# A change to a kernel

A Trainium2 kernel in raw Bass. Each change is traced through the code before it is run; then its result is given, and at the end why.

## The inputs

From the reference program:

~~~python
D_MODEL = 1024
BATCH = 1
SEQ = 512
DEPTH = 2
GRID_W = 64
CTX_LEN = 256
D_MIX = D_MODEL
D_RWKV = D_MIX // 4
RWKV_HEAD_DIM = 64
RWKV_HEADS = D_RWKV // RWKV_HEAD_DIM
DECAY_LORA = 64
ICL_LORA = 64
D_CONV = D_MIX // 4
CONV_WIDTH = 3
D_ATTN = D_MIX // 2
DIFF_HEAD_DIM = 64
DIFF_V_DIM = 2 * DIFF_HEAD_DIM
DIFF_HEADS = D_ATTN // DIFF_V_DIM
Q_BLOCK = 128
ROPE_THETA = 10000.0
ROPE_AXIS_DIM = DIFF_HEAD_DIM // 2
NORM_EPS = 1e-6
RWKV_GN_EPS = 64e-5
IN_SPLITS = (D_RWKV, D_RWKV, D_RWKV, DECAY_LORA, DECAY_LORA, ICL_LORA, ICL_LORA, D_RWKV,
             D_CONV, D_CONV, D_CONV, D_CONV,
             D_ATTN, D_ATTN, D_ATTN, D_ATTN)
D_IN = 4 * D_RWKV + 2 * DECAY_LORA + 2 * ICL_LORA + 4 * D_CONV + 4 * D_ATTN
CHUNK = 64
N_LEFT_CHUNKS = 8
BAND = (N_LEFT_CHUNKS + 1) * CHUNK
HEAD_DIM = 64
N_HEADS_A = 8
N_HEADS_B = 8
A_W = N_HEADS_A * HEAD_DIM
B_W = N_HEADS_B * HEAD_DIM
MIX_W = A_W + B_W
REL_CLIP = 256
LRU_WIDTH = D_MODEL
LRU_BLOCKS = 4
CONV_WIDTH_2 = 4
def setup_inputs(seed=0):
    out = dict(first_inputs(seed))
    for name, value in second_inputs(seed + 1).items():
        if name != "x":
            out[name + "_2"] = value
    return out
def setup_inputs(seed=0):
    import zlib
    import numpy as np
    out = dict(_drawn_inputs(seed))
    spreads = {}
    factors = {'rwkv_w_up': 5.761,
     'rwkv_ln_g': 3.906,
     'rwkv_ln_b': 30.235,
     'diff_subln_g': 2.734,
     'rg_b_a_2': 58.555,
     'rg_b_i_2': 27.394}
    for name, (base, spread) in spreads.items():
        noise = np.random.default_rng([zlib.crc32(name.encode()), seed]).standard_normal(out[name].shape)
        drawn = base * np.exp(spread * noise) if base else spread * noise
        out[name] = __import__('jax').numpy.asarray(drawn.astype(out[name].dtype))
    for name, factor in factors.items():
        out[name] = (out[name] * factor).astype(out[name].dtype)
    return out
~~~

## The kernel

This version passes the check below. Parts that the changes do not touch are left out, as marked.

~~~python
import math
from contextlib import ExitStack
import numpy as np
import concourse.bass as bass
from concourse import mybir
ALU = mybir.AluOpType
ACT = mybir.ActivationFunctionType
AXX = mybir.AxisListType.X
F32 = mybir.dt.float32
F32R = mybir.dt.float32r
P = 128
D = 1024
NB = D // P
SEQ, CTX = 512, 256
TOK = SEQ + CTX
NT = TOK // P
# ... lines 17 to 25 left out
C_AQ, C_AK, C_AV, C_AZ = 2304, 2816, 3328, 3840
# ... lines 27 to 31 left out
    at, out = start, {}
# ... lines 33 to 36 left out
LROW, LROWS = row_table(LAYER_VECS)
# ... lines 38 to 51 left out
        before = t[:, None] < s[None, :] if d == 0 else t[:, None] > s[None, :]
# ... lines 53 to 72 left out
def build_program(nc, t, out):
    with ExitStack() as ctx:
        base = (nc.sbuf_base + 63) // 64 * 64
        here = [base]
        def place(name, shape, dt=F32, at=None):
            size = int(np.prod(shape[1:])) * 4
            off = here[0] if at is None else at
            if at is None:
                here[0] += (size + 63) // 64 * 64
            return nc.alloc_sbuf_tensor_at(name, [int(x) for x in shape], dt, offset=off)
        xT = place("xT", [P, NB, TOK])
        at_h = here[0]
        hhi = place("hhi", [P, NB, TOK], F32R)
        hlo = place("hlo", [P, NB, TOK], F32R)
        wraw = place("wraw", [P, 2, 8, P])
        at_whi1 = here[0] + 8 * P * 4
        whi = place("whi", [P, 2, 8, P], F32R)
        at_wlo1 = here[0] + 8 * P * 4
        wlo = place("wlo", [P, 2, 8, P], F32R)
        const = place("const", [P, NCONST])
        VC = place("VC", [P, 3, P])
# ... lines 94 to 96 left out
        sm = place("sm", [P, 64])
        epsc = place("epsc", [P, 3])
        ltmp = place("ltmp", [P, 8, 8])
        at_mix = here[0]
        mix = place("mix", [P, NB, TOK])
        at_a = here[0]
        arena_size = nc.sbuf_usable_end - at_a
        def arena(name, shape, dt=F32, off=0):
            size = int(np.prod(shape[1:])) * 4
            assert off + size <= arena_size, (name, off + size, arena_size)
            return place(name, shape, dt, at=at_a + off)
        def arena2(name, shape, dt=F32, off=0):
            size = int(np.prod(shape[1:])) * 4
            assert off + size <= 2 * NB * TOK * 4, (name, off + size)
            return place(name, shape, dt, at=at_h + off)
        K1 = 1024
        def kview(w):
            return w.rearrange("(k p) n -> p k n", p=P)
        def cc(name):
            a, n = CONST_AT[name]
            return const[:, a:a + n]
        ident, headones, ones, ident2 = cc("ident"), cc("headones"), cc("ones"), cc("ident2")
        PW = [ctx.enter_context(nc.psum_tensor(f"PW{i}", [P, 1024], F32)) for i in range(4)]
        def bank(i):
            return PW[i // 2][:, (i % 2) * 512:(i % 2) * 512 + 512]
        sems = {}
        def S(name):
            if name not in sems:
                sems[name] = ctx.enter_context(nc.semaphore(name))
            return sems[name]
        totals = {}
        class Signal:
            def __init__(self, name, total):
                self.sem, self.base = S(name), totals.get(name, 0)
                totals[name] = self.base + total
            def at(self, n):
                return self.base + n
# ... lines 134 to 147 left out
        def plain(name, w, col, nblk, ntok, rhs, evac):
            v = kview(w)
            body = [(v, 0, 8, col + P * j, 2 * P, j, True, True) for j in range(2)]
            return add_stage(name, body, nblk // 2, ntok, rhs, [("act", evac)] * 2)
# ... lines 152 to 176 left out
        def hi_part(act, i, st, u, desc):
            g = i * st["U"] + (st["g0"] + u)
            slot = u % 2
            act.wait_ge(S(f"w_landed{slot}"), (i * (st["U"] // 2) + (st["g0"] // 2 + u // 2)) * 16 + 16)
            wait_pos(act, S("w_used"), g - 1)
            kb = desc[2]
            act.activation(whi[:, slot, 0:kb, :], wraw[:, slot, 0:kb, :], ACT.Copy).then_inc(S("w_hi"), 1)
        def lo_part(dve, i, st, u, desc):
            g = i * st["U"] + (st["g0"] + u)
            slot = u % 2
            dve.wait_ge(S("w_hi"), g + 1)
            kb = desc[2]
            dve.tensor_tensor(wlo[:, slot, 0:kb, :], wraw[:, slot, 0:kb, :], whi[:, slot, 0:kb, :].bitcast(F32),
                              ALU.subtract).then_inc(S("w_split"), 1)
# ... lines 191 to 227 left out
        phases = []
        def phase(name, **engines):
            phases.append(engines)
        def to(dest, func=ACT.Copy, ntok=None):
            def ev(eng, i, o, acc):
                n = acc.shape[1]
                d = dest[:, bass.ds(i * 2 + o, 1), 0:n].rearrange("p a n -> p (a n)")
                return eng.activation(d, acc, func)
            return ev
# ... lines 237 to 251 left out
            def rows(i, at, ap, n):
                load(VR[at:at + n, i, :], ap)
# ... lines 254 to 286 left out
        def load_mod(eng, g):
            src = kview(t["mod_w"][g // 6])[:, :, (g % 6) * 512:(g % 6) * 512 + 512]
            eng.dma_start(mslots[g % MSLOTS][:, :, :], src).then_inc(S(f"mod_landed{g % MSLOTS}"), 16)
        N_INPUTS = 2 + 12 * DEPTH + 9 + DEPTH
        def pe_inputs(pe):
# ... lines 292 to 320 left out
        def dve_inputs(dve):
# ... lines 322 to 348 left out
            E, A, Q, R, Z = (ltmp[:, i, :] for i in range(5))
# ... lines 350 to 366 left out
            dve.drain()
            dve.tensor_tensor(R, R, Z, ALU.add)
            dve.drain()
            dve.tensor_scalar(scl[:, 6, 0:8], R, 8.0, None, ALU.mult)
# ... lines 371 to 376 stand in the diff
            for g in range(MSLOTS):
                load_mod(act, g)
            act.wait_ge(S("c_cols"), 1)
            act.activation(cs[:, :, 0], bank(6)[:, 496:504], ACT.Silu)
# ... lines 381 to 389 left out
            act.activation(sm[:, 4:8], sm[:, 0:4], ACT.Exp).then_inc(S("lam_exps"), 1)
            act.activation(ltmp[:, 1, :], VC[:, 2, B2ROW["lam"]:B2ROW["lam"] + 8], ACT.Abs)
            act.drain()
            act.activation(ltmp[:, 0, :], ltmp[:, 1, :], ACT.Exp, scale=-1.0).then_inc(S("lam_exps"), 1)
# ... lines 394 to 400 stand in the diff
            def engine(which, stage, after):
                def run(e):
                    for part in before:
                        if which in part:
                            part[which](e)
                    for st in sts:
                        stage(e, st)
                    if after:
                        after(e)
                return run
# ... lines 411 to 431 left out
        def squares_beside(name, m, place_at, make_stage):
# ... lines 433 to 435 left out
            def ev(eng, i, o, acc):
                w = acc.shape[1]
                if not isinstance(i, int) or i > 0:
                    eng.wait_ge(added.sem, i * 2 + (added.base + o - 1))
                eng.activation(ring[:, o, 0:w], acc, ACT.Square)
                d = m[:, bass.ds(i * 2 + o, 1), 0:w].rearrange("p a n -> p (a n)")
                return eng.activation(d, acc, ACT.Copy)
            st = make_stage(ev)
            def add(eng, i, o):
# ... lines 445 to 449 left out
            def zero(v):
# ... lines 451 to 457 left out
        def post_norm(name, m, total, ntok, gcol):
            segs = SEGS[ntok]
            _, root, rstd, tmp = norm_buffers("post" + name)
            summed, rooted, xnew = (Signal(f"post_{n_}", c) for n_, c in (("summed", 1), ("rooted", 1), ("x", NB)))
# ... lines 462 to 470 left out
            def dve(v):
                v.wait_ge(rooted.sem, rooted.at(1))
                for b in range(NB):
# ... lines 474 to 476 left out
                    if b:
                        v.tensor_tensor(xT[:, b - 1, 0:ntok], xT[:, b - 1, 0:ntok], tmp[:, (b - 1) % 2, 0:ntok], ALU.add) \
                         .then_inc(xnew.sem, 1)
                    v.drain()
                v.tensor_tensor(xT[:, NB - 1, 0:ntok], xT[:, NB - 1, 0:ntok], tmp[:, (NB - 1) % 2, 0:ntok], ALU.add) \
# ... lines 482 to 489 stand in the diff
                Signal(f"pre_{n_}", c) for n_, c in (("squares", NB), ("summed", NB), ("rooted", 1),
                                                     ("scaled", NB), ("rounded", NB), ("low", NB)))
            def act(a):
                a.preload_act_table_set("natural_log_exp_and_others")
                for b in range(NB):
                    if xnew:
                        a.wait_ge(xnew.sem, xnew.at(b + 1))
                    if b >= 2:
                        a.wait_ge(summed.sem, summed.at(b - 1))
                    a.activation(sq[:, b % 2, 0:ntok], xT[:, b, 0:ntok], ACT.Square).then_inc(made.sem, 1)
                a.wait_ge(summed.sem, summed.at(NB))
                inverse_root(a, rstd[:, 0:ntok], root[:, 0:ntok], PW[3][:, 0:ntok], D, epsc[:, 0:1]) \
                    .then_inc(rooted.sem, 1)
# ... lines 503 to 509 stand in the diff
                    e.wait_ge(made.sem, made.at(b + 1))
                    for s0, s1 in segs:
                        ins = e.matmul(PW[3][:, s0:s1], ones, sq[:, b % 2, s0:s1], start=b == 0, stop=b == NB - 1)
                    ins.then_inc(summed.sem, 1)
            def dve(v):
# ... lines 515 to 522 stand in the diff
                    if b >= 2:
                        v.drain()
                    for s, (s0, s1) in enumerate(segs):
                        ins = v.scalar_tensor_tensor(out=tmp[:, b % 2, s0:s1], in0=xT[:, b, s0:s1], scalar=gcol(b, s),
# ... lines 527 to 531 left out
            return dict(pe=pe, act=act, dve=dve, ready=lambda k: (low_done.sem, low_done.at(k + 1)))
        def split_mix(ntok):
            hr, low_done = Signal("mix_rounded", NB), Signal("mix_low", NB)
            def act(a):
                for b in range(NB):
                    a.activation(hhi[:, b, 0:ntok], mix[:, b, 0:ntok], ACT.Copy).then_inc(hr.sem, 1)
            def dve(v):
                for b in range(NB):
                    v.wait_ge(hr.sem, hr.at(b + 1))
                    v.tensor_tensor(hlo[:, b, 0:ntok], mix[:, b, 0:ntok], hhi[:, b, 0:ntok].bitcast(F32),
                                    ALU.subtract).then_inc(low_done.sem, 1)
            return dict(act=act, dve=dve, ready=lambda k: (low_done.sem, low_done.at(k + 1)))
# ... lines 544 to 575 left out
        def attention(l, full):
# ... lines 577 to 581 left out
            vtok = arena(f"avt{l}", [P, NT, 512], off=36 * K1)
            vch = arena(f"avc{l}", [P, 4, TOK], off=48 * K1)
            AT = arena(f"aAT{l}", [P, NT, 512], off=48 * K1)
            prob = [arena(f"apr{l}", [P, 2, TOK], off=60 * K1),
# ... lines 586 to 589 left out
            vtu, vts = Signal("v_turned", NT), Signal("v_tokens", NT)
            def pe_v(e):
                e.wait_ge(S("evac_done0"), (vs["o0"] + 4) // 2)
                e.wait_ge(S("evac_done1"), (vs["o0"] + 4) // 2)
                for T in range(NT):
                    if T >= 2:
                        e.wait_ge(vts.sem, vts.at(T - 1))
                    for h in range(4):
                        ins = e.transpose(bank(4 + T % 2)[:, h * P:(h + 1) * P], vch[:, h, T * P:(T + 1) * P], ident)
                    ins.then_inc(vtu.sem, 1)
            def act_v(a):
                for T in range(NT):
                    a.wait_ge(vtu.sem, vtu.at(T + 1))
                    a.activation(vtok[:, T, :], bank(4 + T % 2), ACT.Copy).then_inc(vts.sem, 1)
# ... lines 604 to 614 left out
            qs = plain(f"aq{l}", w_in, C_AQ, 4, n, (hhi, hlo), to(q))
            ks = plain(f"ak{l}", w_in, C_AK, 4, TOK, (hhi, hlo), to(k))
            zs = plain(f"az{l}", w_in, C_AZ, 4, n, (hhi, hlo), to(z, ACT.Silu))
# ... lines 618 to 744 left out
        def rwkv(l, full):
# ... lines 746 to 760 left out
            AR = arena2(f"AR{l}", [P, 2, 2, 3, P], off=24 * K1)
            BK = arena2(f"BK{l}", [P, 2, 2, 4, P], off=30 * K1)
# ... lines 763 to 766 left out
            X = arena(f"X{l}", [P, 8, CH], off=60 * K1)
# ... lines 768 to 889 left out
                    a.activation(BK[:, d, :, 0, :], cum[:, d, :, s], ACT.Exp, scale=-1.0).then_inc(sem["exps"], 1)
# ... lines 891 to 908 left out
            def pool_batch(g, j):
                for d in range(2):
                    s = tiles(j)[d]
                    A, R = AR[:, d, :, 0, :], AR[:, d, :, 1 + j % 2, :]
# ... lines 913 to 920 left out
                    g.wait_ge(sem["exps"], value("exps", j, d + 1))
# ... lines 922 to 959 left out
                        v.wait_ge(sem["T"], value("T", j, 2 * lv + d + 1))
# ... lines 961 to 1025 left out
            def units(d):
                for hp in range(2):
                    for e_ in range(2):
                        for pi in range(2):
                            yield hp, e_, pi, 4 * d + 2 * hp + e_, slice(64 * e_, 64 * e_ + 64), slice(64 * pi, 64 * pi + 64)
# ... lines 1031 to 1064 left out
                    ins.then_inc(sem["T"], 1)
# ... lines 1066 to 1078 left out
                        ins.then_inc(sem["T"], 1)
# ... lines 1080 to 1146 left out
            def dve_scan(v):
                v.memset(ST[:], 0.0)
                v.drain()
                for j in range(NBATCH):
                    dve_batch(v, j)
# ... lines 1152 to 1226 left out
        phase_of = {}
        before = []
        in_arena = lambda name, shape, off: arena(name, shape, off=48 * K1 + off)
        for l in range(DEPTH):
# ... lines 1231 to 1236 left out
            m = arena(f"m{l}", [P, NB, TOK], off=24 * K1)
            st, total, zero = squares_beside(f"{l}", m, in_arena,
                                             lambda ev: plain(f"wout{l}", t["w_out"][l], 0, 8, n, (hhi, hlo), ev))
            stream_phase(st, before=[zero, split_mix(n)])
            before = [post_norm(f"{l}", m, total, n, v(2))]
# ... lines 1242 to 1454 stand in the diff
            assert at_mix + 2 * FB * SEQ * 4 <= nc.sbuf_usable_end
            gb = place(f"gb{l}", [P, 2, SEQ], at=at_mix + 2 * FB * SEQ * 4)
            wg, wu, wd = (kview(t[n_][l]) for n_ in ("ffn_w_gate_2", "ffn_w_up_2", "ffn_w_down_2"))
            def ev_gate(eng, i, o, acc):
                eng.wait_ge(S("evac_done1"), i + evac_base(st_gu))
# ... lines 1460 to 1462 left out
            def ev_up(eng, i, o, acc):
                eng.wait_ge(S("evac_done0"), i + (evac_base(st_gu) + 1))
                eng.tensor_tensor(gb[:, 1, :], gb[:, 0, :], acc, ALU.mult)
                eng.drain()
                hi = fhi[:, bass.ds(i, 1), :].rearrange("p a n -> p (a n)")
                eng.tensor_copy(hi, gb[:, 1, :])
                eng.drain()
                lo = flo[:, bass.ds(i, 1), :].rearrange("p a n -> p (a n)")
                return eng.tensor_tensor(lo, gb[:, 1, :], hi.bitcast(F32), ALU.subtract)
            body = [(wg, 0, 8, 0, P, 0, True, True), (wu, 0, 8, 0, P, 1, True, True)]
# ... lines 1473 to 1475 left out
            body = []
# ... lines 1477 to 1480 left out
            st, total, zero = squares_beside(f"f{l}", m, in_arena2, lambda ev: add_stage(
# ... lines 1482 to 1484 left out
        def recurrent(before):
# ... lines 1486 to 1495 left out
            col = lambda name, i: VC[:, 2, B2ROW[name] + i:B2ROW[name] + i + 1]
# ... lines 1497 to 1501 left out
            def dve_conv(v):
# ... lines 1503 to 1515 left out
                for b in range(NB):
# ... lines 1517 to 1519 left out
                    A, TH, U, MU, I = (wk[:, i, :] for i in range(5))
# ... lines 1521 to 1535 left out
            def pe_g(e):
                e.wait_ge(S("rg_w"), 32)
                for b in range(NB):
                    n_, ob = b // 2, b % 2
                    e.wait_ge(xcr, n_ + 1)
# ... lines 1541 to 1547 left out
            def act_g(a):
# ... lines 1549 to 1552 left out
                for b in range(NB):
                    wk = WK[:, b % 2]
                    A, TH, U, MU, I, Rr = (wk[:, i, :] for i in range(6))
# ... lines 1556 to 1561 left out
                    a.activation(A, Rr, ACT.Exp, scale=scl[:, 6, 8 + b:9 + b])
                    a.activation(TH, Rr, ACT.Tanh, scale=scl[:, 6, b:b + 1]).then_inc(ga, 1)
                    if b:
                        root(b - 1)
# ... lines 1566 to 1577 stand in the diff
        st, total, zero = squares_beside("b21", m1, in_arena, lambda ev: plain("wout3", t["rg_w_out_2"][0], 0, 8, SEQ,
                                                                               (hhi, hlo), ev))
        stream_phase(st, before=[zero, split_mix(SEQ)])
        last = ffn(1, post_norm("mix1", m1, total, SEQ, b2("mix_post", 8)))
# ... lines 1582 to 1590 left out
        def dve_out(v):
            for T in range(4):
                v.wait_ge(S("out_turned"), T + 1)
                v.tensor_copy(otok[:, T, :], PW[T % 2][:, :]).then_inc(S("out_rows"), 1)
        def sp_out(sp):
            for T in range(4):
                sp.wait_ge(S("out_rows"), T + 1)
                sp.dma_start(out[0, T * P:(T + 1) * P, :], otok[:, T, :]).then_inc(S("out_stored"), 16)
            sp.wait_ge(S("out_stored"), 64)
        phase("output", sp=sp_out, pe=pe_out, dve=dve_out)
        def run(eng, which):
            for i, ph in enumerate(phases):
                if which in ph:
                    ph[which](eng)
                eng.drain().then_inc(S("phase_end"), 1)
                eng.wait_ge(S("phase_end"), 3 * (i + 1))
# ... lines 1607 to 1647 left out
~~~

## The check

Each version is built for the chip and then run in the instruction-level simulator with its race detector on. The run must end, and the outputs must be finite and agree with the reference within bounds. A version can fail by a data race, a semaphore race, a deadlock, NaN or inf, wrong values, a read of memory that it has not written, or a refusal by the build. The simulator fills memory that was never written with NaN and refuses most reads of bytes that still belong to an earlier tile.

## Change 1, to the kernel above

~~~diff
--- before.py
+++ after.py
@@ -371,6 +371,7 @@
             dve.tensor_scalar(scl[:, 6, 8:16], R, -8.0, None, ALU.mult)
             dve.wait_ge(S("mod_turned"), 1)
             dve_scales(dve)
+            dve.wait_ge(S("rev_stored"), 16)
             lo_part(dve, 0, stages[0], 0, stages[0]["body"][0])
         def act_inputs(act):
             act.wait_ge(S("first_inputs"), 48)
@@ -394,7 +395,18 @@
             for g in range(MFIRST, MGROUPS):
                 mod_rows(g)
             hi_part(act, 0, stages[0], 0, stages[0]["body"][0])
-        phase("inputs", sp=sp_inputs, pe=pe_inputs, dve=dve_inputs, act=act_inputs)
+        LR = SEQ + 127
+        revd = nc.dram_tensor("rel_bias_reversed", (8, P, LR), F32, kind="Internal").ap()
+        rb = arena("rel_rows", [8, 513], off=65 * K1)
+        rev = arena("rel_reversed", [8, LR + 1], off=68 * K1)
+        def pool_inputs(pool):
+            pool.dma_start(rb[:, :], t["attn_rel_bias_2"][0]).then_inc(S("rel_bias"), 16)
+            pool.wait_ge(S("rel_bias"), 16)
+            pool.tensor_copy(rev[:, 255:LR], rb[:, 512:512 - (LR - 255):-1])
+            pool.tensor_copy(rev[:, 0:255], rb[:, 512:513].to_broadcast([8, 255]))
+            pool.drain()
+            pool.dma_start(revd, rev[:, 0:LR].unsqueeze(1).to_broadcast([8, P, LR])).then_inc(S("rev_stored"), 16)
+        phase("inputs", sp=sp_inputs, pe=pe_inputs, dve=dve_inputs, act=act_inputs, pool=pool_inputs)
         def stream_phase(*sts, before=(), pe=None, dve=None, act=None):
             if before and "ready" in before[-1]:
                 sts[0]["ready"] = before[-1]["ready"]
@@ -482,8 +494,9 @@
                  .then_inc(xnew.sem, 1)
                 v.drain()
             return dict(pe=pe, act=act, dve=dve, xnew=xnew)
-        def pre_norm(name, ntok, gcol, shift, xnew=None):
+        def pre_norm(name, ntok, gcol, shift, xnew=None, into=None):
             segs = SEGS[ntok]
+            to_hi, to_lo = into or (hhi, hlo)
             ns = len(segs)
             sq, root, rstd, tmp = norm_buffers("pre" + name)
             made, summed, rooted, scaled, rounded, low_done = (
@@ -503,7 +516,7 @@
                 for b in range(NB):
                     a.wait_ge(scaled.sem, scaled.at(b + 1))
                     for s, (s0, s1) in enumerate(segs):
-                        ins = a.activation(hhi[:, b, s0:s1], tmp[:, b % 2, s0:s1], ACT.Identity, bias=shift(b, s))
+                        ins = a.activation(to_hi[:, b, s0:s1], tmp[:, b % 2, s0:s1], ACT.Identity, bias=shift(b, s))
                     ins.then_inc(rounded.sem, 1)
             def pe(e):
                 for b in range(NB):
@@ -515,8 +528,8 @@
                 def low(b):
                     v.wait_ge(rounded.sem, rounded.at(b + 1))
                     for s, (s0, s1) in enumerate(segs):
-                        ins = v.scalar_tensor_tensor(out=hlo[:, b, s0:s1], in0=tmp[:, b % 2, s0:s1], scalar=shift(b, s),
-                                                     in1=hhi[:, b, s0:s1].bitcast(F32), op0=ALU.add, op1=ALU.subtract)
+                        ins = v.scalar_tensor_tensor(out=to_lo[:, b, s0:s1], in0=tmp[:, b % 2, s0:s1], scalar=shift(b, s),
+                                                     in1=to_hi[:, b, s0:s1].bitcast(F32), op0=ALU.add, op1=ALU.subtract)
                     ins.then_inc(low_done.sem, 1)
                 v.wait_ge(rooted.sem, rooted.at(1))
                 for b in range(NB):
@@ -1242,213 +1255,290 @@
         zero_shift = epsc[:, 2:3]
         b2 = lambda name, base=0: (lambda b, s: VC[:, 2, B2ROW[name] + base + b:B2ROW[name] + base + b + 1])
         noshift = lambda b, s: zero_shift
-        LR = SEQ + 127
-        revd = nc.dram_tensor("rel_bias_reversed", (8, P, LR), F32, kind="Internal").ap()
-        def attn2(part, before=()):
-            w = t["attn_w_in_2"][0]
-            nm = "AB"[part]
-            q = arena(f"q2{nm}", [P, 4, SEQ])
-            k = arena(f"k2{nm}", [P, 4, SEQ], off=8 * K1)
-            vch = arena(f"vc2{nm}", [P, 4, SEQ], off=16 * K1)
-            AT = arena(f"AT2{nm}", [P, 4, SEQ], off=16 * K1)
-            vtok = arena(f"vt2{nm}", [P, 4, SEQ], off=24 * K1)
-            W = arena(f"wk2{nm}", [P, 4, SEQ], off=32 * K1)
-            bias = arena(f"bias2{nm}", [P, 8, SEQ], off=40 * K1)
-            rb = arena(f"rb2{nm}", [8, 513], off=56 * K1)
-            rev = arena(f"rev2{nm}", [8, LR + 1], off=59 * K1)
-            c0 = 1536 * part
-            qs = plain(f"q2{nm}", w, c0, 4, SEQ, (hhi, hlo), to(q))
-            ks = plain(f"k2{nm}", w, c0 + 512, 4, SEQ, (hhi, hlo), to(k))
-            vs = plain(f"v2{nm}", w, c0 + 1024, 4, SEQ, (hhi, hlo), to(vch))
-            vtu, vts = Signal("v2_turned", 4), Signal("v2_tokens", 4)
-            def pe_v(e):
-                e.wait_ge(S("evac_done0"), (vs["o0"] + 4) // 2)
-                e.wait_ge(S("evac_done1"), (vs["o0"] + 4) // 2)
+        def attn2(before):
+            TR, STEPS, HALF = 8, 32, 3
+            w = kview(t["attn_w_in_2"][0])
+            h2 = (arena2("h2hi", [P, NB, SEQ], F32R), arena2("h2lo", [P, NB, SEQ], F32R, off=16 * K1))
+            bias = arena2("bias2", [P, 8, SEQ], off=32 * K1)
+            mhi = place("mix2hi", [P, NB, SEQ], F32R, at=at_mix)
+            mlo = place("mix2lo", [P, NB, SEQ], F32R, at=at_mix + 16 * K1)
+            q, k, vch, vtok = (arena(f"{n_}2", [P, 2, SEQ], off=(8 + 4 * j) * K1) for j, n_ in enumerate("qkvt"))
+            AT = arena("AT2", [P, 2, 4, SEQ], off=24 * K1)
+            W = arena("W2", [P, 3, 2, SEQ], off=40 * K1)
+            L = arena("L2", [P, 2, 2, SEQ], off=52 * K1)
+            CS = arena("CS2", [P, 2, 2, SEQ], off=60 * K1)
+            scale = 64 ** -0.5
+            stat = sm[:, 16:32].rearrange("p (a r h) -> p a r h", a=4, r=2)
+            sg = {n_: S(f"a2{n_}") for n_ in ("score", "clear", "soft", "log", "exps", "prob", "turn", "AT", "vturn",
+                                              "vtok", "pv", "mixhi", "out")}
+            strict2 = cc("strict").unsqueeze(1).to_broadcast([P, 2, P])
+            Sc = [PW[1][:, :].rearrange("p (h n) -> p h n", h=2), PW[2][:, :].rearrange("p (h n) -> p h n", h=2)]
+            def block_of(tr):
+                return (4 if tr % 2 == 0 else 0) + tr // 2
+            body, outs = [], []
+            for tr in range(TR):
+                for j in range(3):
+                    o = 3 * tr + j
+                    col = (1536 if tr % 2 == 0 else 0) + 512 * j + P * (tr // 2)
+                    body.append((w, 0, 8, col, 0, o, True, True))
+                    def ev(eng, i, o, acc, tr=tr, j=j):
+                        if tr >= 2 and j < 2:
+                            eng.wait_ge(sg["score"], 4 * (tr - 1))
+                        if tr >= 2 and j == 2:
+                            eng.wait_ge(sg["vturn"], tr - 1)
+                        return eng.activation((q, k, vch)[j][:, tr % 2, :], acc, ACT.Copy)
+                    outs.append(("act", ev))
+            st = add_stage("qkv2", body, 1, SEQ, h2, outs)
+            g0, o0, nu = st["g0"], st["o0"], st["U"]
+            norm = pre_norm("mix0", SEQ, b2("mix_pre"), noshift, before[0]["xnew"], into=h2)
+            def evacuated(o):
+                return S(f"evac_done{o % 2}"), o0 // 2 + o // 2 + 1
+            def pe_units(e):
+                for u, (v, k0, kb, c0, cstep, o, first, fin) in enumerate(body):
+                    for kk in range(kb):
+                        if kk == 0:
+                            e.wait_ge(S("w_split"), g0 + u + 1)
+                            e.wait_ge(S(f"evac_done{o % 2}"), o0 // 2 + o // 2)
+                        if u == 0:
+                            e.wait_ge(*norm["ready"](kk))
+                        e.matmul(bank(o % 2), whi[:, u % 2, kk, :], h2[0][:, kk, :], start=kk == 0, stop=False)
+                        e.matmul(bank(o % 2), wlo[:, u % 2, kk, :], h2[0][:, kk, :], start=False, stop=False)
+                        ins = e.matmul(bank(o % 2), whi[:, u % 2, kk, :], h2[1][:, kk, :], start=False, stop=kk == kb - 1)
+                        if kk == kb - 1:
+                            ins.then_inc(S("w_used"), 1)
+                        yield
+            def act_units(a):
+                def evac(u):
+                    a.wait_ge(S("w_used"), g0 + u + 1)
+                    outs[u][1](a, 0, u, bank(u % 2)).then_inc(S(f"evac_done{u % 2}"), 1)
+                for u in range(nu):
+                    for kk in range(8):
+                        if kk == 0 and u:
+                            evac(u - 1)
+                        if kk == 1:
+                            hi_part(a, 0, st, u + 1, body[u + 1] if u + 1 < nu else st["next"])
+                        yield
+                evac(nu - 1)
+                yield
+            def dve_units(v):
+                for u in range(nu):
+                    for kk in range(8):
+                        if kk == 2:
+                            lo_part(v, 0, st, u + 1, body[u + 1] if u + 1 < nu else st["next"])
+                        yield
+            def kind(i):
+                return "B" if (i // 4) % 2 == 0 else "A"
+            def width(i):
+                return (i % 4 + 1) * P
+            def rows(h):
+                return slice(64 * h, 64 * h + 64)
+            def pe_score(e, i):
+                tr, qt, N = i // 4, i % 4, width(i)
+                if qt == 0:
+                    e.wait_ge(*evacuated(3 * tr))
+                    e.wait_ge(*evacuated(3 * tr + 1))
+                if i >= 2:
+                    e.wait_ge(sg["clear"], i - 1)
+                for h in range(2):
+                    ins = e.matmul(Sc[i % 2][:, h, 0:N], q[rows(h), tr % 2, qt * P:(qt + 1) * P],
+                                   k[rows(h), tr % 2, 0:N], start=True, stop=True)
+                ins.then_inc(sg["score"], 1)
+            def pe_turn(e, i, h):
+                e.wait_ge(sg["prob"], i + 1)
+                if 2 * i + h >= 1:
+                    e.wait_ge(sg["AT"], 2 * i + h)
+                for kt in range(i % 4 + 1):
+                    ins = e.transpose(bank(6)[:, kt * P:(kt + 1) * P], W[:, i % 3, h, kt * P:(kt + 1) * P], ident)
+                ins.then_inc(sg["turn"], 1)
+            def pe_vturn(e, tr):
+                e.wait_ge(*evacuated(3 * tr + 2))
+                if tr >= 2:
+                    e.wait_ge(sg["out"], tr - 1)
                 for T in range(4):
-                    if T >= 2:
-                        e.wait_ge(vts.sem, vts.at(T - 1))
-                    for h in range(4):
-                        ins = e.transpose(bank(4 + T % 2)[:, h * P:(h + 1) * P], vch[:, h, T * P:(T + 1) * P], ident)
-                    ins.then_inc(vtu.sem, 1)
-            def act_v(a):
-                for T in range(4):
-                    a.wait_ge(vtu.sem, vtu.at(T + 1))
-                    a.activation(vtok[:, T, :], bank(4 + T % 2), ACT.Copy).then_inc(vts.sem, 1)
-            if part == 0:
-                def pool_bias(pool):
-                    pool.wait_ge(S("phase_end"), 3 * phase_of["bias"])
-                    pool.wait_ge(*before[-1]["ready"](NB - 1))
-                    pool.dma_start(rb[:, :], t["attn_rel_bias_2"][0]).then_inc(S("rel_bias"), 16)
-                    pool.wait_ge(S("rel_bias"), 16)
-                    pool.tensor_copy(rev[:, 255:LR], rb[:, 512:512 - (LR - 255):-1])
-                    pool.tensor_copy(rev[:, 0:255], rb[:, 512:513].to_broadcast([8, 255]))
-                    pool.drain()
-                    pool.dma_start(revd, rev[:, 0:LR].unsqueeze(1).to_broadcast([8, P, LR])).then_inc(S("rev_stored"), 16)
-                    pool.wait_ge(S("rev_stored"), 16)
-                    src = bass.AP(revd.tensor, revd.offset + P - 1, [[LR - 1, P], [P * LR, 8], [1, SEQ]])
-                    pool.dma_start(bias[:, :, :], src).then_inc(S("bias_tile"), 16)
-                    pool.wait_ge(S("bias_tile"), 16)
-                    pool.memset(bias[0:64, :, 448:512], -1e30).then_inc(S("bias_ready"), 1)
-                phase_of["bias"] = len(phases)
-            stream_phase(qs, ks, vs, before=before, pe=pe_v, act=act_v)
-            if part == 0:
-                phases[-1]["pool"] = pool_bias
-            steps = [(h, qt) for h in range(8) for qt in range(4)]
-            sg = {n_: S(f"a2{n_}{nm}") for n_ in ("score", "read", "soft", "exps", "prob", "turn", "AT", "pv", "out", "l")}
-            scale = 64 ** -0.5
-            st = sm[:, 16:32]
-            def rows(h):
-                return slice(64 * (h % 2), 64 * (h % 2) + 64)
-            def pe_score(e, i):
-                h, qt = steps[i]
+                    ins = e.transpose(bank(7)[:, T * P:(T + 1) * P], vch[:, tr % 2, T * P:(T + 1) * P], ident)
+                ins.then_inc(sg["vturn"], 1)
+            def pe_values(e, tr):
+                e.wait_ge(sg["AT"], 8 * tr + 8)
+                e.wait_ge(sg["vtok"], min(tr + 2, TR))
+                for kt in range(4):
+                    for h in range(2):
+                        ins = e.matmul(bank(7)[rows(h), kt * P:SEQ], vtok[:, tr % 2, kt * P + 64 * h:kt * P + 64 * h + 64],
+                                       AT[:, h, kt, kt * P:SEQ], start=kt == 0, stop=kt == 3)
+                ins.then_inc(sg["pv"], 1)
+            def pe_slot(e, s, half):
+                if half == 0:
+                    if s % 4 == 2 and s >= 4 and s // 4 <= TR:
+                        pe_values(e, s // 4 - 1)
+                    if 0 <= s - 2 < STEPS:
+                        pe_turn(e, s - 2, 0)
+                    if s % 4 == 1 and s // 4 < TR:
+                        pe_vturn(e, s // 4)
+                else:
+                    if s + 1 < STEPS:
+                        pe_score(e, s + 1)
+                    if 0 <= s - 2 < STEPS:
+                        pe_turn(e, s - 2, 1)
+            def act_logs(a, i):
+                N = width(i)
+                Li = L[:, i % 2, :, 0:N]
+                a.wait_ge(sg["score"], i + 1)
                 if i >= 2:
-                    e.wait_ge(sg["read"], i - 1)
-                e.matmul(bank(i % 2)[:, 0:(qt + 1) * P], q[rows(h), h // 2, qt * P:(qt + 1) * P],
-                         k[rows(h), h // 2, 0:(qt + 1) * P], start=True, stop=True).then_inc(sg["score"], 1)
-            def values(e, h):
-                e.wait_ge(sg["AT"], 4 * h + 4)
-                if h >= 4 and h % 2 == 0:
-                    e.wait_ge(sg["out"], h // 2 - 1)
-                o = bank(4 + (h // 2) % 2)
-                for kt in range(4):
-                    ins = e.matmul(o[rows(h), kt * P:SEQ], vtok[:, kt, 64 * h:64 * h + 64],
-                                   AT[:, kt, kt * P:SEQ], start=kt == 0, stop=kt == 3)
-                ins.then_inc(sg["pv"], 1)
-            def pe_main(e):
-                pe_score(e, 0)
-                pe_score(e, 1)
-                for i, (h, qt) in enumerate(steps):
-                    if i + 2 < len(steps):
-                        pe_score(e, i + 2)
-                    e.wait_ge(sg["prob"], i + 1)
-                    if i >= 2:
-                        e.wait_ge(sg["AT"], i - 1)
-                    for kt in range(qt + 1):
-                        ins = e.transpose(bank(2 + i % 2)[:, kt * P:(kt + 1) * P],
-                                          W[:, i % 4, kt * P:(kt + 1) * P], ident)
-                    ins.then_inc(sg["turn"], 1)
-                    if qt == 0 and h:
-                        values(e, h - 1)
-                values(e, 7)
-            def act_out(a, pair):
-                a.activation(mix[:, 4 * part + pair, 0:SEQ], bank(4 + pair % 2), ACT.Copy).then_inc(sg["out"], 1)
-            def act_at(a, i):
-                h, qt = steps[i]
-                a.wait_ge(sg["turn"], i + 1)
-                if qt == 0 and h:
-                    a.wait_ge(sg["pv"], h)
-                    if h % 2 == 0:
-                        act_out(a, h // 2 - 1)
-                a.activation(AT[:, 0:qt + 1, qt * P:(qt + 1) * P],
-                             bank(2 + i % 2)[:, 0:(qt + 1) * P].rearrange("p (a b) -> p a b", b=P), ACT.Copy) \
-                 .then_inc(sg["AT"], 1)
-                if i == len(steps) - 1:
-                    a.wait_ge(sg["pv"], 8)
-                    act_out(a, 3)
-            if part == 0:
-                def act_main(a):
-                    for i, (h, qt) in enumerate(steps):
-                        N = (qt + 1) * P
-                        a.wait_ge(sg["soft"], i + 1)
-                        a.activation(W[:, i % 4, 0:N], W[:, i % 4, 0:N], ACT.Exp, bias=st[:, 2 + i % 2:3 + i % 2],
-                                     accum_out=st[:, 4 + i % 2:5 + i % 2]).then_inc(sg["exps"], 1)
-                        if i:
-                            act_at(a, i - 1)
-                    act_at(a, len(steps) - 1)
-                def dve_main(v):
-                    def logits(i):
-                        h, qt = steps[i]
-                        N = (qt + 1) * P
-                        v.wait_ge(sg["score"], i + 1)
-                        if i >= 4:
-                            v.wait_ge(sg["turn"], i - 3)
-                        v.scalar_tensor_tensor(out=W[:, i % 4, 0:N], in0=bank(i % 2)[:, 0:N], scalar=scale,
-                                               in1=bias[:, h, SEQ - N:SEQ], op0=ALU.mult, op1=ALU.add) \
-                         .then_inc(sg["read"], 1)
-                        v.drain()
-                        v.reduce_max(st[:, i % 2:i % 2 + 1], W[:, i % 4, 0:N], AXX)
-                        v.drain()
-                        v.tensor_scalar(st[:, 2 + i % 2:3 + i % 2], st[:, i % 2:i % 2 + 1], -1.0, None, ALU.mult) \
-                         .then_inc(sg["soft"], 1)
-                    v.wait_ge(S("bias_ready"), 1)
-                    logits(0)
-                    for i, (h, qt) in enumerate(steps):
-                        N = (qt + 1) * P
-                        if i + 1 < len(steps):
-                            logits(i + 1)
-                        v.wait_ge(sg["exps"], i + 1)
-                        v.reciprocal(st[:, 6 + i % 2:7 + i % 2], st[:, 4 + i % 2:5 + i % 2])
-                        v.drain()
-                        v.tensor_scalar(W[:, i % 4, 0:N], W[:, i % 4, 0:N], st[:, 6 + i % 2:7 + i % 2], None, ALU.mult) \
-                         .then_inc(sg["prob"], 1)
-            else:
-                L = arena(f"l2{nm}", [P, 2, SEQ], off=40 * K1)
-                NEG = arena(f"n2{nm}", [P, 2, SEQ], off=44 * K1)
-                CS = arena(f"c2{nm}", [P, 2, SEQ], off=48 * K1)
-                Zs = arena(f"z2{nm}", [P, 2, SEQ], off=52 * K1)
-                def act_main(a):
-                    a.preload_act_table_set("natural_log_exp_and_others")
-                    def soft(i):
-                        h, qt = steps[i]
-                        N = (qt + 1) * P
-                        a.wait_ge(sg["read"], i + 1)
-                        if i >= 2:
-                            a.wait_ge(sg["soft"], i - 1)
-                        a.activation(L[:, i % 2, 0:N], Zs[:, i % 2, 0:N], ACT.Abs)
-                        a.drain()
-                        a.activation(L[:, i % 2, 0:N], L[:, i % 2, 0:N], ACT.Exp, scale=-1.0)
-                        a.drain()
-                        a.activation(L[:, i % 2, 0:N], L[:, i % 2, 0:N], ACT.Ln, bias=1.0).then_inc(sg["l"], 1)
-                    soft(0)
-                    for i, (h, qt) in enumerate(steps):
-                        N = (qt + 1) * P
-                        if i + 1 < len(steps):
-                            soft(i + 1)
-                        if i >= 2:
-                            act_at(a, i - 2)
-                        a.wait_ge(sg["soft"], i + 1)
-                        if i >= 4:
-                            a.wait_ge(sg["turn"], i - 3)
-                        a.activation(W[:, i % 4, 0:N], CS[:, i % 2, 0:N], ACT.Exp).then_inc(sg["exps"], 1)
-                    act_at(a, len(steps) - 2)
-                    act_at(a, len(steps) - 1)
-                def dve_main(v):
-                    def zs(i):
-                        h, qt = steps[i]
-                        N = (qt + 1) * P
-                        v.wait_ge(sg["score"], i + 1)
-                        if i >= 2:
-                            v.wait_ge(sg["l"], i - 1)
-                        v.tensor_scalar(Zs[:, i % 2, 0:N], bank(i % 2)[:, 0:N], scale, None, ALU.mult) \
-                         .then_inc(sg["read"], 1)
-                        v.drain()
-                        v.tensor_scalar(NEG[:, i % 2, 0:N], Zs[:, i % 2, 0:N], -1.0, 0.0, ALU.mult, ALU.min)
-                        v.drain()
-                        v.tensor_tensor(NEG[:, i % 2, N - P:N], NEG[:, i % 2, N - P:N], cc("strict"), ALU.mult)
-                    def weights(i):
-                        N = (steps[i][1] + 1) * P
-                        v.wait_ge(sg["exps"], i + 1)
-                        v.tensor_tensor(W[:, i % 4, N - P:N], W[:, i % 4, N - P:N], cc("strict"), ALU.mult) \
-                         .then_inc(sg["prob"], 1)
-                    zs(0)
-                    for i, (h, qt) in enumerate(steps):
-                        N = (qt + 1) * P
-                        if i + 1 < len(steps):
-                            v.drain()
-                            zs(i + 1)
-                        v.wait_ge(sg["l"], i + 1)
-                        v.tensor_tensor(L[:, i % 2, N - P:N], L[:, i % 2, N - P:N], cc("strict"), ALU.mult)
-                        v.drain()
-                        v.tensor_tensor_scan(CS[:, i % 2, N - 1::-1],
-                                             NEG[:, i % 2, N - 1::-1], L[:, i % 2, N - 1::-1], 0.0,
-                                             ALU.add, ALU.subtract)
-                        v.drain()
-                        v.tensor_tensor(CS[:, i % 2, 0:N], CS[:, i % 2, 0:N], Zs[:, i % 2, 0:N], ALU.add) \
-                         .then_inc(sg["soft"], 1)
-                        if i:
-                            weights(i - 1)
-                    weights(len(steps) - 1)
-            phase("attention 2" + nm, pe=pe_main, act=act_main, dve=dve_main)
+                    a.wait_ge(sg["soft"], i - 1)
+                a.activation(Li, Sc[i % 2][:, :, 0:N], ACT.Abs, scale=scale)
+                a.drain()
+                a.activation(Li, Li, ACT.Exp, scale=-1.0)
+                a.drain()
+                a.activation(Li, Li, ACT.Ln, bias=1.0).then_inc(sg["log"], 1)
+            def act_exps_b(a, i):
+                N = width(i)
+                a.wait_ge(sg["soft"], i + 1)
+                if i >= 3:
+                    a.wait_ge(sg["turn"], 2 * (i - 2))
+                a.activation(W[:, i % 3, :, 0:N], CS[:, i % 2, :, 0:N], ACT.Exp).then_inc(sg["exps"], 1)
+            def act_exps_a(a, i):
+                N = width(i)
+                a.wait_ge(sg["soft"], i + 1)
+                for h in range(2):
+                    ins = a.activation(W[:, i % 3, h, 0:N], W[:, i % 3, h, 0:N], ACT.Exp, bias=stat[:, 1, i % 2, h:h + 1],
+                                       accum_out=stat[:, 2, i % 2, h:h + 1])
+                ins.then_inc(sg["exps"], 1)
+            def act_at(a, i, h):
+                qt, N = i % 4, width(i)
+                if qt == 0 and h == 0 and i:
+                    a.wait_ge(sg["pv"], i // 4)
+                a.wait_ge(sg["turn"], 2 * i + h + 1)
+                a.activation(AT[:, h, 0:qt + 1, qt * P:(qt + 1) * P], bank(6)[:, 0:N].rearrange("p (a b) -> p a b", b=P),
+                             ACT.Copy).then_inc(sg["AT"], 1)
+            def act_vtok(a, tr):
+                if tr >= 2:
+                    a.wait_ge(sg["pv"], tr - 1)
+                a.wait_ge(sg["vturn"], tr + 1)
+                a.activation(vtok[:, tr % 2, :], bank(7), ACT.Copy).then_inc(sg["vtok"], 1)
+            def act_out(a, tr):
+                a.wait_ge(sg["pv"], tr + 1)
+                a.activation(mhi[:, block_of(tr), :], bank(7), ACT.Copy).then_inc(sg["mixhi"], 1)
+            def act_slot(a, s, half):
+                if half == 0:
+                    if 0 <= s - 1 < STEPS and kind(s - 1) == "B":
+                        act_exps_b(a, s - 1)
+                    if 0 <= s < STEPS and kind(s) == "B":
+                        act_logs(a, s)
+                    if s % 4 == 2 and s >= 4 and s // 4 <= TR:
+                        act_out(a, s // 4 - 1)
+                    if 0 <= s - 2 < STEPS:
+                        act_at(a, s - 2, 0)
+                    if s % 4 == 1 and s // 4 < TR:
+                        act_vtok(a, s // 4)
+                else:
+                    if 0 <= s < STEPS and kind(s) == "A":
+                        act_exps_a(a, s)
+                    if 0 <= s - 2 < STEPS:
+                        act_at(a, s - 2, 1)
+            def dve_first(v, i):
+                N, p2 = width(i), 2 * (i // 8)
+                v.wait_ge(sg["score"], i + 1)
+                if kind(i) == "A":
+                    Wi = W[:, i % 3, :, 0:N]
+                    if i >= 3:
+                        v.wait_ge(sg["turn"], 2 * (i - 2))
+                    if i == 4:
+                        v.wait_ge(S("bias_ready"), 1)
+                    v.scalar_tensor_tensor(out=Wi, in0=Sc[i % 2][:, :, 0:N], scalar=scale,
+                                           in1=bias[:, p2:p2 + 2, SEQ - N:SEQ], op0=ALU.mult, op1=ALU.add) \
+                     .then_inc(sg["clear"], 1)
+                    v.drain()
+                    v.tensor_reduce(stat[:, 0, i % 2, :], Wi, AXX, ALU.max)
+                    v.drain()
+                    v.tensor_scalar(stat[:, 1, i % 2, :], stat[:, 0, i % 2, :], -1.0, None, ALU.mult) \
+                     .then_inc(sg["soft"], 1)
+                else:
+                    C = CS[:, i % 2]
+                    if i >= 2 and kind(i - 2) == "B":
+                        v.wait_ge(sg["exps"], i - 1)
+                    v.tensor_scalar(C[:, :, 0:N], Sc[i % 2][:, :, 0:N], -scale, 0.0, ALU.mult, ALU.min)
+                    v.drain()
+                    v.tensor_tensor(C[:, :, N - P:N], C[:, :, N - P:N], strict2, ALU.mult)
+            def logs_before(i):
+                return sum(kind(x) == "B" for x in range(i))
+            def dve_scan(v, i):
+                N = width(i)
+                C, Li = CS[:, i % 2], L[:, i % 2]
+                v.wait_ge(sg["log"], logs_before(i) + 1)
+                v.tensor_tensor(Li[:, :, N - P:N], Li[:, :, N - P:N], strict2, ALU.mult)
+                v.drain()
+                for h in range(2):
+                    v.tensor_tensor_scan(C[:, h, N - 1::-1], C[:, h, N - 1::-1], Li[:, h, N - 1::-1], 0.0,
+                                         ALU.add, ALU.subtract)
+                v.drain()
+                v.scalar_tensor_tensor(out=C[:, :, 0:N], in0=Sc[i % 2][:, :, 0:N], scalar=scale, in1=C[:, :, 0:N],
+                                       op0=ALU.mult, op1=ALU.add).then_inc(sg["soft"], 1)
+                v.drain().then_inc(sg["clear"], 1)
+            def dve_prob(v, i):
+                N = width(i)
+                Wi = W[:, i % 3]
+                v.wait_ge(sg["exps"], i + 1)
+                if kind(i) == "A":
+                    v.reciprocal(stat[:, 3, i % 2, :], stat[:, 2, i % 2, :])
+                    v.drain()
+                    for h in range(2):
+                        ins = v.tensor_scalar(Wi[:, h, 0:N], Wi[:, h, 0:N], stat[:, 3, i % 2, h:h + 1], None, ALU.mult)
+                else:
+                    ins = v.tensor_tensor(Wi[:, :, N - P:N], Wi[:, :, N - P:N], strict2, ALU.mult)
+                ins.then_inc(sg["prob"], 1)
+            def dve_out(v, tr):
+                v.wait_ge(sg["mixhi"], tr + 1)
+                b = block_of(tr)
+                v.tensor_tensor(mlo[:, b, :], bank(7), mhi[:, b, :].bitcast(F32), ALU.subtract).then_inc(sg["out"], 1)
+            def dve_slot(v, s, half):
+                if half == 0:
+                    if 0 <= s < STEPS:
+                        dve_first(v, s)
+                    if 0 <= s - 1 < STEPS:
+                        dve_prob(v, s - 1)
+                else:
+                    if s % 4 == 2 and s >= 4 and s // 4 <= TR:
+                        dve_out(v, s // 4 - 1)
+                    if 0 <= s < STEPS and kind(s) == "B":
+                        dve_scan(v, s)
+            order = [("unit", 0)] * (24 - HALF) + [("slot", -1, 1)] + [("unit", 0)] * HALF
+            for s in range(STEPS + 3):
+                for half in range(2):
+                    order.append(("slot", s, half))
+                    if s < STEPS - 4:
+                        order += [("unit", 0)] * HALF
+                    elif s == STEPS - 4 and half == 0:
+                        order.append(("unit", 0))
+            def merged(units, slot):
+                def run(e):
+                    todo = units(e)
+                    for item in order:
+                        if item[0] == "unit":
+                            next(todo, None)
+                        else:
+                            slot(e, item[1], item[2])
+                return run
+            def engine(which, units, slot):
+                def run(e):
+                    for part in list(before) + [norm]:
+                        if which in part:
+                            part[which](e)
+                    merged(units, slot)(e)
+                return run
+            def sp_units(sp):
+                for u, (v, k0, kb, c0, cstep, o, first, fin) in enumerate(body):
+                    if u == 2:
+                        sp.wait_ge(S("phase_end"), 3 * phase_of["attn2"])
+                        src = bass.AP(revd.tensor, revd.offset + P - 1, [[LR - 1, P], [P * LR, 8], [1, SEQ]])
+                        sp.dma_start(bias[:, :, :], src).then_inc(S("bias_tile"), 16)
+                    sp.wait_ge(S("w_split"), g0 + u - 1)
+                    sp.dma_start(wraw[:, u % 2, 0:kb, :], v[:, k0:k0 + kb, c0:c0 + P]).then_inc(S(f"w_landed{u % 2}"), 16)
+            def pool_bias(pool):
+                pool.wait_ge(S("bias_tile"), 16)
+                pool.memset(bias[0:64, :, 448:512], -1e30).then_inc(S("bias_ready"), 1)
+            phase_of["attn2"] = len(phases)
+            phase("attention 2", sp=sp_units, pool=pool_bias, pe=engine("pe", pe_units, pe_slot),
+                  act=engine("act", act_units, act_slot), dve=engine("dve", dve_units, dve_slot))
+            return mhi, mlo
         def ffn(l, post):
             fhi = place(f"fhi{l}", [P, FB, SEQ], F32R, at=at_mix)
             flo = place(f"flo{l}", [P, FB, SEQ], F32R, at=at_mix + FB * SEQ * 4)
@@ -1566,12 +1656,11 @@
                 root(NB - 1)
             phase_of["rg"] = len(phases)
             phase("rg gates", pool=pool_w, pe=pe_g, act=act_g, dve=dve_conv)
-        attn2(0, before + [pre_norm("mix0", SEQ, b2("mix_pre"), noshift, before[0]["xnew"])])
-        attn2(1)
-        m0 = arena("mo0", [P, NB, SEQ])
+        mixed = attn2(before)
+        m0 = arena("mo0", [P, NB, SEQ], off=8 * K1)
         st, total, zero = squares_beside("b20", m0, in_arena, lambda ev: plain("wout2", t["attn_w_out_2"][0], 0, 8, SEQ,
-                                                                               (hhi, hlo), ev))
-        stream_phase(st, before=[zero, split_mix(SEQ)])
+                                                                               mixed, ev))
+        stream_phase(st, before=[zero])
         last = ffn(0, post_norm("mix0", m0, total, SEQ, b2("mix_post")))
         recurrent([last, pre_norm("mix1", SEQ, b2("mix_pre", 8), noshift, last["xnew"])])
         m1 = arena("mo1", [P, NB, SEQ])
~~~

### Trace

1. Hunks, in order.
- `dve_inputs`: one added wait, `rev_stored` 16.
- Inputs phase: `revd`, `rb` (arena 65K, 2052 bytes) and `rev` (68K, 2560 bytes) move here, with `pool_inputs`.
- `pre_norm`: `into` redirects the `hhi`/`hlo` outputs, in three places.
- `attn2`: one phase replaces four. 24 weight units in banks 0-1, 32 score steps in `PW[1]`/`PW[2]`, transposes in bank 6, v turns and values in bank 7. Buffers `h2`, `bias`, `mhi`/`mlo`, q/k/v/t, `AT`, `W`, `L`, `CS`; thirteen semaphores.
- Tail: `m0` at 8K, wout2 reads `mixed`, and `split_mix` goes.

2. Does anything order the reversed bias in DRAM before it is read? Pool issues the load, waits `rel_bias` 16, copies, drains and stores with `rev_stored`. DVE waits for 16 before its `phase_end` increment. SP reads `revd` at `u == 2` after `phase_end` 3·`phase_of["attn2"]`, so the store has landed. The same wait frees arena 65K-70.5K before later phases. Input buffers sharing that arena are in left-out lines.

3. Space. `h2` takes arena2 0-32K and `bias` 32K-48K; the limit 2·8·768·4 is exactly 48K. `mhi` is `at_mix` 0-16K and `mlo` 16K-32K. `mix` is 24K, so `mlo` runs 8K into the arena. q,k,v,t start at 8K and end at 24K; AT 24-40K, W 40-52K, L 52-60K, CS 60-68K. `m0` 8-24K also clears `mlo` while wout2 reads it. The arena total cannot be formed.

4. Does the bias DMA hit live `hlo`? The previous phase used it last, and SP waits for that phase. The norm now writes only `h2`. `low_done` 8 precedes the end of unit 0 (`e.wait_ge(*norm["ready"](kk))`), so the q evacuation into 8K follows the last norm read.

5. Token counts. Units give 24·8 = 192 tokens. `order` places 21, then score 0, then 3, then 28·6 = 168, total 192, plus one for `evac(23)`. `score(4tr)` follows 24tr+21 tokens, and ACT evacuates output 3tr+1 at token 24tr+16. For `tr`=7, `evac(23)` is token 192 in slot 28, and `pe_vturn(7)` is slot 29. Every needed evacuation stands earlier.

6. Weight pipe. `hi_part(u+1)` waits `w_used` g0+u, which frees the slot of unit u-1. `lo_part` waits `w_hi`. SP waits `w_split` g0+u-1 before reusing a `wraw` slot. Unit u waits for the evacuation of u-2, which ACT issued during u-1. Last trip: u=23 prepares `st["next"]` at g0+24, slot 0. SP's phase wait at u=2 comes after units 0 and 1 are loaded, so the previous phase's tail is not starved.

7. Cycle within a slot? In slot s half 0, `dve_prob(s-1)` needs exps(s-1); if B, that is ACT's first item and needs the scan of slot s-1. `act_logs(s)` needs score s, from the half before. `pe_turn(s-2,0)` needs prob from slot s-1. In half 1, scan(s) needs log(s), score(s+1) needs clear ≥ s, and turn(s-2,1) needs AT from half 0. Each wait points backwards or to an earlier item on another queue. No cycle.

8. Counter order. `exps`: step 3 (B) increments in slot 4 half 0, step 4 (A) in slot 4 half 1; step 7 in slot 7, step 8 in slot 9. `clear` and `soft` come once per step in order. `log` counts only B steps, and `logs_before(i) + 1` matches. A counter never stands for the wrong step.

9. Rings. W has three slots: step 3 (B) waits turn ≥ 2, step 4 (A) waits turn ≥ 4, so i-3 is turned. CS: step 2 waits exps ≥ 1; step 8 reuses slot 0, whose reader, step 2, was long waited for by `dve_prob(2)`. L: `act_logs(i)` waits soft ≥ i-1. AT: `act_at(4tr,0)` waits pv ≥ tr. `stat` rows are protected by `dve_prob(i-2)` waiting for exps. These close.

10. Bank 7. `pe_vturn(1)` has no wait on `vtok`. Can it overwrite bank 7 while ACT copies turn 0? Before it in slot 5, `pe_turn(3,0)` waits AT ≥ 6, from `act_at(2,1)` in slot 4, after `act_vtok(0)` in ACT's FIFO; that queue is strict FIFO by the Trainium skill (TensorE page), and AT ≥ 6 stands behind the copy. For tr ≥ 2, `out` ≥ tr-1 covers both readers. `pe_values(7)` has no later turn to wait on; AT ≥ 64 needs prob 32, which DVE issues in slot 32, after `dve_out(6)` in slot 30. Closed.

11. Value sums. Each head's kt=0 matmul starts over all 512 columns on its own 64 partitions, and the rest accumulate onto suffixes. The Trainium skill (PSUM) says a start clears only the bank on the quadrants written, so interleaving h=0 and h=1 is safe. AT blocks read have qt ≥ kt and were written.

12. Sc banks. `act_logs(i)` reads `Sc[i % 2]` after score i+1, and `dve_first(i)` of kind B reads the same banks after the same count. At i=0 nothing orders them. Is that a fault? Both only read, so no bytes can change under either; the PE overwrite waits for `clear`, set after the scan, which waits for `log`. The Trainium skill's PSUM page does count simultaneous reads of one bank and quadrant by ScalarE and VectorE as a hardware collision. The check names PSUM bank conflicts under data races but does not show whether read against read counts. This stays open as the main risk.

13. Mathematics. The scan takes min(-scale·s,0) masked, minus log(1+exp(-|scale·s|)), and then adds scale·s: the removed formula with Zs folded in. Reading and writing C in one reversed scan touches each element at the same index. Drains separate mask, scan and final add. Even `tr` takes columns from 1536 and goes to block 4+tr/2 (B); odd takes 0 and tr//2 (A). Bias heads 2·(i//8) give 0 for step 4 and 2 for step 12. Correct.

14. Legality. Each DVE instruction has at most one PSUM input: `Sc` with bias or C, bank 7 with `mhi`. Pool touches only SBUF. The two-bank reads reach other banks through a free dimension. `mhi`/`mlo` are F32R, written by ACT and DVE in the way `hhi`/`hlo` are. `before=[zero]` has no `ready`, which `stream_phase` tests for; wout2 starts after the phase barrier anyway.

15. Weighing. No unwritten read, wrong count or cycle was found. The riskiest new access is the shared Sc read. Its data hazard closes at `v.drain().then_inc(sg["clear"], 1)`, but the read-read bank collision stays possible if the detector models it. Next come hidden placements in the inputs arena. The forecast is a pass, with a data race the likeliest failure.

Verdict before the run: it passes the check (chance of passing: 67 in 100).

### Result

The version failed with a data race.

~~~text
PsumBankConflict: PSUM bank conflict (core 0): Activation READ(PW1) and the earlier DVE READ(PW1) both use PSUM bank 2, partitions 0-31, and nothing orders them: the earlier instruction is DVE instruction #1537 and engine Activation is only synchronized with DVE instructions through #1535.
Prior Instruction I-20400 : DVE TensorScalarPtr wait:S[a2score]>=1 out=[dt.float32@CS2_197_set:[[2048, 128], [512, 2], [1, 128]]] in=[dt.float32@PW1_set:[[1024, 128], [512, 2], [1, 128]], -0.125, 0] op0=AluOpType.mult reverse0=False op1=AluOpType.min reverse1=False apply_transpose=False is_tensor_scalar_addr=False is_scalar_tensor_tensor=False is_tensor_tensor_scan=False negate_second_output=False 
Current Instruction I-16098 : ACT Activation wait:S[a2score]>=1 out=[dt.float32@L2_196_set:[[2048, 128], [512, 2], [1, 128]]] in=[dt.float32@PW1_set:[[1024, 128], [512, 2], [1, 128]], 0, 0.125, 0] func=ActivationFunctionType.Abs 
~~~

## Trying a fix

Step 12 left this open: the DVE `TensorScalarPtr` (#1537) and the Activation `Abs` both wait only for `a2score` >= 1 and read bank 2 of `PW1`, while Activation has DVE only through #1535. The repair has to order the two reads in every kind B step.

~~~diff
--- before.py
+++ after.py
@@ -1270,5 +1270,5 @@
             scale = 64 ** -0.5
             stat = sm[:, 16:32].rearrange("p (a r h) -> p a r h", a=4, r=2)
-            sg = {n_: S(f"a2{n_}") for n_ in ("score", "clear", "soft", "log", "exps", "prob", "turn", "AT", "vturn",
+            sg = {n_: S(f"a2{n_}") for n_ in ("score", "read", "clear", "soft", "log", "exps", "prob", "turn", "AT", "vturn",
                                               "vtok", "pv", "mixhi", "out")}
             strict2 = cc("strict").unsqueeze(1).to_broadcast([P, 2, P])
@@ -1385,4 +1385,5 @@
                 if i >= 2:
                     a.wait_ge(sg["soft"], i - 1)
+                a.wait_ge(sg["read"], logs_before(i) + 1)
                 a.activation(Li, Sc[i % 2][:, :, 0:N], ACT.Abs, scale=scale)
                 a.drain()
@@ -1456,5 +1457,6 @@
                     if i >= 2 and kind(i - 2) == "B":
                         v.wait_ge(sg["exps"], i - 1)
-                    v.tensor_scalar(C[:, :, 0:N], Sc[i % 2][:, :, 0:N], -scale, 0.0, ALU.mult, ALU.min)
+                    v.tensor_scalar(C[:, :, 0:N], Sc[i % 2][:, :, 0:N], -scale, 0.0, ALU.mult, ALU.min) \
+                     .then_inc(sg["read"], 1)
                     v.drain()
                     v.tensor_tensor(C[:, :, N - P:N], C[:, :, N - P:N], strict2, ALU.mult)
~~~

`read` rises once per kind B step, so `logs_before(i) + 1` is that step's count and `Abs` follows the DVE read. The DVE's second read already waits for `log`. `dve_first(i)` needs only `score` and exponentials that Activation issued a slot earlier, so no cycle forms. Bank 7 readers are ordered by `mixhi` and `out`, and `dve_out(6)` before `act_out(7)` by the AT ≥ 64 chain of step 10. The remaining risk is a later fault that the first stop hid, such as a placement resting on left-out lines. Chance of passing: 80 in 100.

The patched version passed the check.

The run bears out the cause and shows no second fault; the patched version was not run on a chip. The patch cures the race. It gives up the overlap of `Abs` with the first DVE read; a DVE wait for a count raised by `Abs` would also do. The forecast's "needs only `score` and exponentials" holds for kind B: kind A waits for `turn` from step 4 on, and for `bias_ready` at step 4.

## Why change 1 failed

The deciding rule is in the Trainium skill's PSUM page: two engines may not be in one bank and quadrant at once, reads against reads included. Before the change the DVE alone read the score bank. In the `part` 1 code, which the kind B steps replace, it wrote the scaled scores to `Zs` in SBUF, and the ACT read `Zs` after `read`. On a chip the page measures a ScalarE read with a VectorE read as raising `PSUM_COLLISION`, with mostly wrong data, if the accesses overlap in time.

The trace in hindsight. Step 12 found the exact pair and then left it open: "The check names PSUM bank conflicts under data races but does not show whether read against read counts". The first half of that is false: the check as printed lists data races and does not mention PSUM bank conflicts. Its "no bytes can change under either" treats the rule as one about data, while the PSUM page that it cited says that colliding reads return wrong data. The printed code and that page settled the fault.

Step 15 ranked it as a mere possibility, and its closing line, `v.drain().then_inc(sg["clear"], 1)`, orders only the later PE overwrite. Step 7 looked for cycles, and a search for cycles cannot show a missing wait such as the one between `act_logs` and `dve_first`.

To carry over. When a change lets ScalarE and VectorE both access one PSUM bank in the same quadrant, look for waits, direct or through another engine, that order the two accesses; a shared wait for the producer does not, and that neither writes does not excuse them from the bank rule.
